# A change to a kernel

A Trainium2 kernel in raw Bass. Each change is traced through the code before it is run; then its result is given, and at the end why.

## The inputs

From the reference program:

~~~python
D_MODEL = 1024
BATCH = 1
SEQ = 256
DEPTH = 2
HEAD_DIM = 64
N_HEADS = D_MODEL // HEAD_DIM
N_HEADS_DIL = (3 * N_HEADS) // 4
N_HEADS_FOX = N_HEADS - N_HEADS_DIL
D_DIL = N_HEADS_DIL * HEAD_DIM
D_FOX = N_HEADS_FOX * HEAD_DIM
D_MIX = D_DIL + D_FOX
D_PROJ = 3 * D_DIL + 3 * D_FOX + N_HEADS_FOX
DILATED_PATTERNS = ((128, 1), (512, 4), (2048, 16))
BLOCK = 128
ROPE_THETA = 10000.0
N_EXPERTS = 16
N_GROUPS = 4
EXPERTS_PER_GROUP = N_EXPERTS // N_GROUPS
TOP_K = 2
D_FF_EXPERT = D_MODEL
DEEPNORM_ALPHA = (2.0 * DEPTH) ** 0.25
DEEPNORM_BETA = (8.0 * DEPTH) ** -0.25
LN_EPS = 1e-5
RMS_EPS = 1e-6
kernel_name = 'hymba_longnet_fox_grouped_moe_deepnorm'
_drawn_inputs = setup_inputs
def setup_inputs(seed: int = 0) -> dict:
    key = jax.random.key(seed)
    ks = jax.random.split(key, 16)
    f32 = jnp.float32
    def nrm(k, shape, scale):
        return jax.random.normal(k, shape, f32) * scale
    x = jax.random.normal(ks[0], (BATCH, SEQ, D_MODEL), f32)
    col_scale = jnp.concatenate([
        jnp.ones((2 * D_DIL,), f32), jnp.full((D_DIL,), DEEPNORM_BETA, f32),
        jnp.ones((2 * D_FOX,), f32), jnp.full((D_FOX,), DEEPNORM_BETA, f32),
        jnp.ones((N_HEADS_FOX,), f32)])
    w_in = nrm(ks[1], (DEPTH, D_MODEL, D_PROJ), D_MODEL ** -0.5) * col_scale
    b_forget = 3.0 + nrm(ks[2], (DEPTH, N_HEADS_FOX), 0.5)
    g_dil = 1.0 + nrm(ks[3], (DEPTH, D_DIL), 0.02)
    g_fox = 1.0 + nrm(ks[4], (DEPTH, D_FOX), 0.02)
    w_out = nrm(ks[5], (DEPTH, D_MIX, D_MODEL), D_MIX ** -0.5 * DEEPNORM_BETA)
    ln1_g = 1.0 + nrm(ks[6], (DEPTH, D_MODEL), 0.02)
    ln1_b = nrm(ks[7], (DEPTH, D_MODEL), 0.02)
    w_router = nrm(ks[8], (D_MODEL, N_EXPERTS), D_MODEL ** -0.5)
    b_router = nrm(ks[9], (N_EXPERTS,), 0.01)
    w_gate = nrm(ks[10], (DEPTH, N_EXPERTS, D_MODEL, D_FF_EXPERT), D_MODEL ** -0.5)
    w_up = nrm(ks[11], (DEPTH, N_EXPERTS, D_MODEL, D_FF_EXPERT), D_MODEL ** -0.5)
    w_down = nrm(ks[12], (DEPTH, N_EXPERTS, D_FF_EXPERT, D_MODEL), D_FF_EXPERT ** -0.5 * DEEPNORM_BETA)
    ln2_g = 1.0 + nrm(ks[13], (DEPTH, D_MODEL), 0.02)
    ln2_b = nrm(ks[14], (DEPTH, D_MODEL), 0.02)
    return {'x': x, 'w_in': w_in, 'b_forget': b_forget, 'g_dil': g_dil, 'g_fox': g_fox,
            'w_out': w_out, 'ln1_g': ln1_g, 'ln1_b': ln1_b, 'w_router': w_router,
            'b_router': b_router, 'w_gate': w_gate, 'w_up': w_up, 'w_down': w_down,
            'ln2_g': ln2_g, 'ln2_b': ln2_b}
def setup_inputs(seed=0):
    import zlib
    import numpy as np
    out = dict(_drawn_inputs(seed))
    spreads = {}
    factors = {'g_fox': 3.08, 'g_dil': 3.034}
    for name, (base, spread) in spreads.items():
        noise = np.random.default_rng([zlib.crc32(name.encode()), seed]).standard_normal(out[name].shape)
        drawn = base * np.exp(spread * noise) if base else spread * noise
        out[name] = __import__('jax').numpy.asarray(drawn.astype(out[name].dtype))
    for name, factor in factors.items():
        out[name] = (out[name] * factor).astype(out[name].dtype)
    return out
~~~

## The kernel

This version passes the check below. Parts that the changes do not touch are left out, as marked.

~~~python
from contextlib import ExitStack
import numpy as np
import concourse.bass as bass
from concourse import mybir
ALU = mybir.AluOpType
ACT = mybir.ActivationFunctionType
AX = mybir.AxisListType
F32 = mybir.dt.float32
I32 = mybir.dt.int32
P = 128
DEPTH, SEQ, D = 2, 256, 1024
HD = 64
N_DIL, N_FOX = 12, 4
# ... lines 14 to 20 left out
TB = SEQ // P
KB = D // P
# ... lines 23 to 27 left out
NEXP, NGRP, EPG = 16, 4, 4
W = 64
T = 32
# ... lines 31 to 35 left out
MOST = NEXP + 2 * SEQ // (W + 1)
ITEMS = MOST + 1
SLOTS = 20
AT_ONCE = 2
EVEN, UP, DOWN, ODD, ODD_UP = 0, 4, 8, 12, 16
TURNS = NEXP + 1
HALF_TURNS = NEXP // 2 + 1
# ... lines 43 to 60 left out
def constants():
# ... lines 62 to 67 left out
    for b in range(TB):
# ... lines 69 to 72 left out
        at = b * P
# ... lines 74 to 96 left out
def lay_out(inputs):
# ... lines 98 to 104 left out
    for c in range(2):
        for i, slot in enumerate(V_SLOT[c]):
            by_slot[slot] = slots_of(values[:, :, c * CH:(c + 1) * CH], 4)[:, i]
    w_in = np.stack([by_slot[i] for i in range(len(by_slot))], 1)
    wf = np.moveaxis(a["w_in"][:, :, ZF:].reshape(DEPTH, KB, P, N_FOX), 1, 2).reshape(DEPTH, P, KB * N_FOX)
    bf = np.broadcast_to(a["b_forget"][:, None], (DEPTH, P, N_FOX))
    gm = np.concatenate([a["g_dil"], a["g_fox"]], 1).reshape(DEPTH, KB, P).transpose(0, 2, 1)
    wr = np.moveaxis(a["w_router"].reshape(KB, P, NEXP), 0, 1).reshape(P, KB * NEXP)
    br = np.broadcast_to(a["b_router"], (P, NEXP))
    ln = np.stack([a["ln1_g"], a["ln1_b"], a["ln2_g"], a["ln2_b"]], 1)
    ln1_by_dim = [a[n].reshape(DEPTH, KB, P).transpose(0, 2, 1) for n in ("ln1_g", "ln1_b")]
    out = {"x": a["x"], "w_in": w_in, "w_out": slots_of(a["w_out"], 2),
           **{n: slots_of(a[n], 2 * AT_ONCE) for n in ("w_gate", "w_up", "w_down")},
           "small": np.concatenate([wf, bf, gm, *ln1_by_dim], 2), "router": np.concatenate([wr, br], 1), "ln": ln,
           "consts": constants()}
    return {n: np.ascontiguousarray(v, dtype=np.float32) for n, v in out.items()}
def build(nc, x, w_in, w_out, w_gate, w_up, w_down, small, router, ln, consts, out):
    with ExitStack() as ctx:
        def sb(name, shape, dt=F32):
            return ctx.enter_context(nc.sbuf_tensor(name, shape, dt))
        def sem(name):
            return ctx.enter_context(nc.semaphore(name))
        ring = sb("ring", [P, SLOTS, 2048])
        wout = ring[:, ODD:ODD + 4, :].rearrange("p s (k n) -> p (s k) n", n=D)
        cst = sb("cst", [P, C_END])
        h = sb("h", [P, TB, D])
        work = sb("work", [P, 5888])
        early_home = ring[:, ODD_UP:ODD_UP + 2, :].rearrange("p s n -> p (s n)")
        late_home = ring[:, ODD_UP + 2:ODD_UP + 4, :].rearrange("p s n -> p (s n)")
# ... lines 134 to 138 left out
        actT = late_home[:, 0:2048].rearrange("p (k s) -> p k s", k=KB)
        fox_bias = late_home[:, 2048:3584].rearrange("p (f s) -> p f s", f=N_FOX)
        sq = late_home[:, 3584:4096].rearrange("p (b s) -> p b s", b=2)
        ln_gb = sb("ln_gb", [P, 2, D])
        params = sb("params", [P, KB * N_FOX + N_FOX + 3 * KB])
        wf = params[:, 0:KB * N_FOX].rearrange("p (k n) -> p k n", n=N_FOX)
        bf = params[:, KB * N_FOX:KB * N_FOX + N_FOX].unsqueeze(1)
        gmix, ln1_g, ln1_b = (params[:, KB * N_FOX + N_FOX + i * KB:KB * N_FOX + N_FOX + (i + 1) * KB]
                              for i in range(3))
        rparams = sb("rparams", [P, KB * NEXP + NEXP])
        wr = rparams[:, 0:KB * NEXP].rearrange("p (k e) -> p k e", e=NEXP)
        br = rparams[:, KB * NEXP:].unsqueeze(1)
# ... lines 151 to 154 left out
        row_inv = sb("row_inv", [P, 2, TB])
        rms = sb("rms", [P, 3, 2, TB])
        stats = sb("stats", [P, TB, 2, 6])
        mv = sb("mv", [P, TB, 2])
        lnt = sb("lnt", [P, 3, TB])
# ... lines 160 to 166 stand in the diff
        wr_tot = sb("wr_tot", [P, 2, NEXP])
        sel = sb("sel", [P, TB, NEXP])
        rank_tab = sb("rank_tab", [P, TB, NEXP])
        gate_tab = sb("gate_tab", [P, TB, NEXP])
        tab = sb("tab", [P, 3, NEXP])
# ... lines 172 to 175 left out
        itab = sb("itab", [P, 2, ITEMS])
        startf = sb("startf", [P, DEPTH + 1])
        start_i = sb("start_i", [P, DEPTH + 1], I32)
        n_i = sb("n_i", [P, DEPTH], I32)
        expert_i = sb("expert_i", [P, DEPTH * ITEMS], I32)
        kind_i = sb("kind_i", [P, DEPTH * ITEMS], I32)
        ended_i = sb("ended_i", [P, (DEPTH + 1) * NEXP], I32)
        v_tok = work[:, 0:2048].rearrange("p (t c) -> p t c", t=TB)
        raw = work[:, 0:2048].rearrange("p (t c) -> p t c", t=TB)
        oT = work[:, 2048:4096].rearrange("p (k s) -> p k s", k=KB)
        qk_raw = work[:, 4096:5120].rearrange("p (b s) -> p b s", b=2)
        turned_sin = work[:, 5120:5632]
        cum_by_head = work[0:N_FOX, 2048:3072].rearrange("p (f s) -> p f s", f=N_FOX)
# ... lines 189 to 197 stand in the diff
        lo = ctx.enter_context(nc.psum_tensor("lo", [P, 4, 512], F32))
        acc = ctx.enter_context(nc.psum_tensor("acc", [P, 4, 512], F32))
        lo_flat = lo[:].rearrange("p b c -> p (b c)")
        acc_tok = acc[:].rearrange("p (t b) c -> p t (b c)", t=TB)
        ident = cst[:, C_ID:C_ID + P]
        alpha_ident = cst[:, C_AID:C_AID + P]
        tri0 = cst[:, C_TRI0:C_TRI0 + SEQ]
        ones = cst[:, C_TRI0 + P:C_TRI0 + 2 * P]
        iota = cst[:, C_IOTA:C_IOTA + SEQ]
# ... lines 207 to 212 stand in the diff
        turned = sem("turned")
        actT_act = sem("actT_act")
        actT_dve = sem("actT_dve")
        forget_z = sem("forget_z")
# ... lines 217 to 243 left out
        proj_done = sem("proj_done")
# ... lines 245 to 255 left out
        plan_ready = sem("plan_ready")
        dve_step = sem("dve_step")
        place_ready, gathered, xg_ready = sem("place_ready"), sem("gathered"), sem("xg_ready")
        gate_half, up_half, down_half = sem("gate_half"), sem("up_half"), sem("down_half")
# ... lines 260 to 262 left out
        down_done, y_ready, scattered = sem("down_done"), sem("y_ready"), sem("scattered")
        passed = sem("passed")
# ... lines 265 to 268 left out
        expert_v = [w.rearrange("l e s p f -> p l e s f") for w in (w_gate, w_up, w_down)]
# ... lines 270 to 273 left out
        def _(sp):
            sp.sem_inc(proj_done, 1)
            def load_small(layer):
                sp.dma_start(params[:], small[bass.ds(layer, 1)].rearrange("l p n -> p (l n)")).then_inc(small_full, 16)
            sp.dma_start(cst[:, C_ID:C_ID + P], consts[:, C_ID:C_ID + P]).then_inc(ident_full, 16)
            sp.dma_start(h[:], x_v).then_inc(x_full, 16)
            matrix_read = ((gate_half, gate_done), (up_half, up_done), (down_half, down_done))
            def load_half(layer, m, expert, first, i):
                s = first + i * AT_ONCE
                src = expert_v[m][:, bass.ds(layer, 1), bass.ds(expert, 1), i, :]
                sp.dma_start(ring[:, s:s + AT_ONCE, :].rearrange("p s n -> p (s n)"),
                             src.rearrange("p l e f -> p (l e f)")).then_inc(ring_full[s], 16)
            def load_first(layer, m, expert, first, turn):
                for i in range(2):
# ... lines 288 to 293 stand in the diff
                    load_half(layer, m, expert, first, i)
            with sp.Fori(0, DEPTH) as l:
                turn = sp.snap(l + 1)
                for s in range(ODD + 4):
                    if s == 2:
                        sp.wait_ge(proj_done, 2 * l + 1)
                        load_small(l)
                    if s == 4:
                        sp.sem_inc(passed, 1)
                        with sp.If(l < 1):
                            sp.dma_start(cst[:, P:C_END], consts[:, P:C_END]).then_inc(const_full, 16)
                            sp.dma_start(rparams[:], router).then_inc(const_full, 16)
                        sp.sem_inc(passed, 1)
                    if s % 4 == 0:
                        read, expert = {EVEN: (gate_done, NEXP - 2), UP: (up_done, NEXP - 2),
                                        DOWN: (down_done, NEXP - 1), ODD: (gate_done, NEXP - 1)}[s]
                        with sp.If(l > 0):
                            items = sp.value_load(ended_i[0:1, bass.ds(l * NEXP + expert, 1)], min_val=1,
                                                  max_val=MOST * DEPTH)
                            sp.wait_ge(read, items)
                            sp.sem_inc(passed, 1)
                    src = (w_in_v[:, bass.ds(l, 1), s, :] if s < ODD else w_out_v[:, bass.ds(l, 1), s - ODD, :])
# ... lines 316 to 325 stand in the diff
                sp.sem_inc(passed, 1)
                def ended(e):
                    return sp.value_load(ended_i[0:1, bass.ds((l + 1) * NEXP + e, 1)], min_val=1, max_val=MOST * DEPTH)
# ... lines 329 to 346 stand in the diff
        @block.gpsimd
        def _(pool):
            def load_norm(layer, which):
                for i in range(2):
                    v = ln[bass.ds(layer, 1), 2 * which + i]
                    pool.dma_start(ln_gb[:, i, :], v.rearrange("l d -> (l d)").partition_broadcast(P)).then_inc(ln_full, 16)
            with pool.Fori(0, DEPTH) as l:
# ... lines 354 to 360 stand in the diff
        def _(pe):
            def turn_block(src, t, release=None):
                for b in range(2):
                    for i in range(4):
                        k = 4 * b + i
                        mm = nc.tensor.transpose(lo[:, 2 * t + b, i * P:(i + 1) * P], src[:, t, k * P:(k + 1) * P],
                                                 ident)
                        if release is not None and k == 0:
                            mm.then_inc(release, 1)
                    mm.then_inc(turned, 1)
            def seed(t):
                for half in range(2):
                    nc.tensor.matmul(acc[:, 2 * t + half, :], alpha_ident, h[:, t, half * 512:(half + 1) * 512],
                                     start=True, stop=False, skip_group_check=True)
            def full_of(s, fulls):
                return fulls[2] if s % AT_ONCE else fulls[DOWN <= s < ODD]
            def values(l, u, ks, fulls, release=None):
                c, t = u // TB, u % TB
                if u >= 1 and ks[0] == 0:
                    pe.wait_ge(v_copied, UNITS * l + u)
                for k in ks:
                    s = V_SLOT[c][k // 4]
                    if t == 0 and k % 4 == 0:
                        pe.wait_ge(ring_full[s], full_of(s, fulls))
                    mm = nc.tensor.matmul(acc[:, 3 if u else 1, :], actT[:, k, t * P:(t + 1) * P],
                                          ring[:, s, (k % 4) * CH:(k % 4 + 1) * CH],
                                          start=(k == 0), stop=(k == KB - 1), skip_group_check=True)
                    if release is not None and k == ks[0]:
                        mm.then_inc(release, 1)
                    if t == 1 and k == 3:
                        mm.then_inc(ring_free[s], 1)
                    if k == KB - 1:
                        mm.then_inc(v_done, 1)
            def queries_keys(l, p, ks, fulls, release=None):
                s = QK_SLOT[p]
                if ks[0] == 0:
# ... lines 397 to 400 left out
                    pe.wait_ge(ring_full[s], full_of(s, fulls))
                for k in ks:
                    for i in range(2):
                        at = k * 2 * P + i * P
                        mm = nc.tensor.matmul(acc[:, 1, i * SEQ:(i + 1) * SEQ], ring[:, s, at:at + P], actT[:, k, :],
                                              start=(k == 0 and i == 0), stop=(k == KB - 1), skip_group_check=True)
                        if release is not None and k == ks[0] and i == 0:
                            mm.then_inc(release, 1)
                if ks[-1] == KB - 1:
# ... lines 410 to 449 left out
            def sum_squares(g):
                for t in range(TB):
                    at = (g * TB + t) * N_FOX
                    mm = nc.tensor.matmul(lo[:, 1, at:at + N_FOX], sq_sum[:, g, t * P:(t + 1) * P], ones[:, 0:N_FOX],
                                          start=(g == 0 and t == 0), stop=True, skip_group_check=True)
                mm.then_inc(ssq_done, 1)
            def mix(l, t, ks, banks, first, last, fulls):
                for k in ks:
                    if t == 0 and k % 2 == 0:
                        pe.wait_ge(ring_full[ODD + k // 2], full_of(ODD + k // 2, fulls))
                    pe.wait_ge(o_copied, PAIRS * l + k + 1)
                    for half in range(2):
                        mm = nc.tensor.matmul(banks[half], oT[:, k, t * P:(t + 1) * P],
                                              wout[:, k, half * 512:(half + 1) * 512],
                                              start=(k == first), stop=(k == last), skip_group_check=True)
                    if t == 1 and k in (1, 3):
                        mm.then_inc(ring_free[ODD + k // 2], 1)
                return mm
            def gather(ks, release=None):
                for k in ks:
                    for t in range(TB):
                        mm = nc.tensor.matmul(lo[:, 2 + k // 4, (k % 4) * P:(k % 4 + 1) * P],
                                              h[:, t, k * P:(k + 1) * P], place_t[:, t],
                                              start=(k % 4 == 0 and t == 0), stop=(t == 1), skip_group_check=True)
                        if release is not None and k == ks[0] and t == 0:
# ... lines 475 to 493 stand in the diff
                        pe.wait_ge(ring_full[gate + i], gate_full)
                        pe.wait_ge(ring_full[up + i], up_full)
# ... lines 496 to 509 stand in the diff
                turn_gates()
                for b in range(4):
                    mm = nc.tensor.transpose(lo[:, 1, b * W:(b + 1) * W], act[0:W, b * P:(b + 1) * P], ident[0:W, 0:W])
# ... lines 513 to 529 stand in the diff
            def scatter_halves(g):
                pe.wait_ge(y_ready, g + 1)
                for t in range(TB):
                    for half in range(2):
                        r = slice(half * W, (half + 1) * W)
                        mm = nc.tensor.matmul(acc[:, 2 * t + half, :], place_gt[r, t * P:(t + 1) * P], y[r, 0:512],
                                              start=False, stop=True, skip_group_check=True)
                mm.then_inc(scattered, 1)
            def narrow_matrix(m, bank, first, full):
                for i in range(4):
                    if i % AT_ONCE == 0:
# ... lines 541 to 550 stand in the diff
                for b in range(4):
                    mm = nc.tensor.transpose(lo[:, 1, b * P:(b + 1) * P], act[:, b * P:(b + 1) * P], ident)
                mm.then_inc(act_turned, 1)
# ... lines 554 to 575 stand in the diff
                for i in range(4):
                    if i % AT_ONCE == 0:
# ... lines 578 to 587 stand in the diff
                                             ident)
                mm.then_inc(act_turned, 1)
                turn_gates()
# ... lines 591 to 604 stand in the diff
                for t in range(TB):
                    for half in range(2):
                        mm = nc.tensor.matmul(acc[:, 2 * t + half, :], place_gt[:, t * P:(t + 1) * P],
                                              y[:, half * 512:(half + 1) * 512],
                                              start=False, stop=True, skip_group_check=True)
                mm.then_inc(scattered, 1)
# ... lines 611 to 618 left out
            def logits(t, ks):
                for k in ks:
                    mm = nc.tensor.matmul(lo[:, 1 - t, 0:NEXP], actT[:, k, t * P:(t + 1) * P],
                                          wr_ln[:, k, :], start=(k == 0), stop=(k == KB - 1), skip_group_check=True)
                if ks[-1] == KB - 1:
                    mm.then_inc(logits_done, 1)
            def forget_gates(l):
                pe.wait_ge(small_full, l * SMALL + SMALL)
                for t in range(TB):
                    for k in range(KB):
                        mm = nc.tensor.matmul(acc[:, 0, t * N_FOX:(t + 1) * N_FOX], actT[:, k, t * P:(t + 1) * P],
                                              wf[:, k, :], start=(t == 0 and k == 0), stop=(k == KB - 1),
# ... lines 631 to 655 left out
            with pe.Fori(0, DEPTH) as l:
                pe.wait_ge(plan_ready, l + 1)
                start = pe.value_load(start_i[0:1, bass.ds(l, 1)], min_val=0, max_val=MOST * DEPTH)
                fulls = (pe.snap(l * (16 * HALF_TURNS) + 16), pe.snap(l * (16 * TURNS) + 16), pe.snap(l * 16 + 16))
                first_half, second_half = range(4), range(4, KB)
                pe.wait_ge(h_ready, 4 * l + 1)
# ... lines 662 to 664 left out
                pe.wait_ge(h_ready, 4 * l + 2)
# ... lines 666 to 671 left out
                for p in range(PAIRS):
# ... lines 673 to 694 left out
                    if p == 7:
                        mix(l, 0, (2, 3), x_banks[0], 0, 5, fulls)
                scores(l, 7)
                turn_probs(l, 6)
                mix(l, 0, (4, 5), x_banks[0], 0, 5, fulls).then_inc(dil_done, 1)
# ... lines 700 to 703 left out
                mix(l, 1, (0, 1), x_banks[1], 0, 5, fulls)
                turn_probs(l, 7)
                mix(l, 1, (2,), x_banks[1], 0, 5, fulls)
                weigh_values(l, 7)
                mix(l, 1, (3,), x_banks[1], 0, 5, fulls)
# ... lines 709 to 711 left out
                mix(l, 0, (6, 7), y_banks[0], 6, 7, fulls).then_inc(proj_done, 1)
                mix(l, 1, (4, 5), x_banks[1], 0, 5, fulls).then_inc(dil_done, 1)
                pe.wait_ge(raw_ready, 2 * l + 1)
                turn_raw(0, (acc[:, 0, :], lo[:, 1, :]), ring_free[ODD + 2])
                mix(l, 1, (6, 7), y_banks[1], 6, 7, fulls).then_inc(proj_done, 1)
# ... lines 717 to 719 left out
                turn_raw(1, y_banks[1], ring_free[ODD + 3])
                logits(0, second_half)
                pe.wait_ge(actT_act, 8 * l + 8)
                logits(1, range(KB))
                for t in range(TB):
                    pe.wait_ge(h_ready, 4 * l + 3 + t)
# ... lines 726 to 735 left out
                turn0 = pe.snap(start + l + 1)
# ... lines 737 to 739 left out
                n = pe.value_load(n_i[0:1, bass.ds(l, 1)], min_val=NEXP, max_val=MOST)
                gather(second_half)
                with pe.Fori(0, n) as j:
                    g = pe.snap(start + j)
                    turn = pe.snap(turn0 + j)
                    expert = pe.value_load(expert_i[0:1, bass.ds(l * ITEMS + j, 1)], min_val=0, max_val=NEXP - 1)
                    kind = pe.value_load(kind_i[0:1, bass.ds(l * ITEMS + j, 1)], min_val=0, max_val=KINDS - 1)
                    odd = pe.snap(expert % 2)
                    full = pe.snap(l * (16 * TURNS) + expert * 16 + 32)
# ... lines 749 to 761 stand in the diff
                                narrow_matrix(0, 0, EVEN, even_full)
                                narrow_matrix(1, 1, UP, even_full)
# ... lines 764 to 770 stand in the diff
                                wide_matrix(1, 2, UP, even_full)
# ... lines 772 to 778 stand in the diff
        def _(a):
            def root(out_ap, in_ap):
                return nc.scalar.activation(out_ap, in_ap, ACT.Sqrt)
            def ln_root_of(l, which, t):
                a.wait_ge(var_ready, 4 * l + 2 * which + t + 1)
                root(lnt[:, 1, t:t + 1], lnt[:, 0, t:t + 1]).then_inc(ln_root, 1)
            def copy_turned(l, use, t, banks):
                for b, bank in enumerate(banks):
                    a.wait_ge(turned, 8 * l + 4 * use + 2 * t + b + 1)
                    nc.scalar.copy(actT[:, 4 * b:4 * b + 4, t * P:(t + 1) * P], bank.rearrange("p (k s) -> p k s", k=4)
# ... lines 789 to 831 left out
            with a.Fori(0, DEPTH) as l:
                a.wait_ge(plan_ready, l + 1)
# ... lines 834 to 867 left out
                a.wait_ge(gathered, a.snap(2 * start + 2 * l + 2))
# ... lines 869 to 871 left out
                a.wait_ge(plan_ready, l + 2)
                a.sem_inc(passed, 1)
                n = a.value_load(n_i[0:1, bass.ds(l, 1)], min_val=NEXP, max_val=MOST)
                with a.Fori(0, n) as j:
                    g = a.snap(start + j)
                    kind = a.value_load(kind_i[0:1, bass.ds(l * ITEMS + j, 1)], min_val=0, max_val=KINDS - 1)
                    with a.If(kind < TINY_KINDS):
                        a.wait_ge(gate_done, g + 1)
                        nc.scalar.activation(silu[0:W, 0:512], lo[W:P, 0, :], ACT.Silu).then_inc(silu_done, 1)
                        a.wait_ge(act_turned, g + 1)
                        nc.scalar.copy(act_t[:, 0:4 * W], lo[:, 1, 0:4 * W]).then_inc(act_t_ready, 1)
                    with a.Else():
                        with a.If(kind < NARROW_KINDS):
                            a.wait_ge(gate_done, g + 1)
                            nc.scalar.activation(silu[:, 0:512], lo[:, 0, :], ACT.Silu).then_inc(silu_done, 1)
                            a.wait_ge(act_turned, g + 1)
                            nc.scalar.copy(act_t[:, 0:512], lo[:, 1, :]).then_inc(act_t_ready, 1)
# ... lines 889 to 900 left out
        def _(v):
# ... lines 902 to 908 left out
            def norm_stats(l, which, t, src):
# ... lines 910 to 912 left out
                v.sem_inc(passed, 1)
                step(nc.vector.bn_aggr(mv[:, t, :], stats[:, t].rearrange("p a b -> p (a b)")))
                nc.vector.tensor_scalar(lnt[:, 0, t:t + 1], mv[:, t, 1:2], LN_EPS, None, ALU.add).then_inc(var_ready, 1)
            def norm_apply(l, which, t, src):
# ... lines 917 to 921 left out
                nc.vector.scalar_tensor_tensor(out=h[:, t, :], in0=h[:, t, :], scalar=lnt[:, 2, t:t + 1],
                                               in1=ln_gb[:, 1, :], op0=ALU.mult, op1=ALU.add).then_inc(h_ready, 1)
# ... lines 924 to 933 left out
            def take_totals():
                at = P + SEQ
# ... lines 936 to 966 left out
            def rope(l, p):
# ... lines 968 to 971 left out
                for q in range(4):
                    to, at = slice(32 * q, 32 * q + 32), slice(32 * (q ^ 1), 32 * (q ^ 1) + 32)
# ... lines 974 to 982 left out
            def mean_squares(l, g):
                v.wait_ge(ssq_done, 2 * l + g + 1)
                at = g * TB * N_FOX
# ... lines 986 to 1011 left out
            def copy_gathered(turn, half):
                v.wait_ge(gathered, turn * 2 + half + 1)
# ... lines 1014 to 1023 left out
            nc.vector.memset(itab[:], 0.0).then_inc(plan_ready, 1)
            v.wait_ge(x_full, 16)
            nc.vector.memset(nsub[:], 0.0).then_inc(h_ready, 1)
            nc.vector.memset(tab[:], 0.0).then_inc(h_ready, 1)
            with v.Fori(0, DEPTH) as l:
                base[0] = v.snap(l * DVE_STEPS)
                v.wait_ge(plan_ready, l + 1)
# ... lines 1031 to 1050 left out
                for p in range(PAIRS):
# ... lines 1052 to 1054 left out
                    if p == 1:
                        v.wait_ge(spread_done, l + 1)
                        for f in range(N_FOX):
                            at = (f % 2) * SEQ
# ... lines 1059 to 1075 left out
                v.sem_inc(dil_taken, 1)
# ... lines 1077 to 1079 left out
                for t in range(TB):
                    v.wait_ge(proj_done, 2 * l + t + 2)
# ... lines 1082 to 1085 left out
                    if t == 0:
                        v.wait_ge(dil_done, 2 * l + 2)
                        for half, bank in enumerate((acc[:, 1, :], lo[:, 0, :])):
                            at = slice(half * 512, (half + 1) * 512)
# ... lines 1090 to 1118 left out
                lower = pscratch[:, 512:512 + NEXP * NEXP].rearrange("p (e f) -> p e f", e=NEXP)
# ... lines 1120 to 1126 left out
                for t in range(TB):
                    nc.vector.tensor_scalar(place_t[:, t, 0:W], iota[:, 0:W], rank_tab[:, t, 0:1], None, ALU.is_equal)
                v.wait_ge(counts_done, l + 1)
                step(nc.vector.tensor_scalar(wide_shift[:], lo[:, 1, 0:1], W + 0.5, float(W), ALU.is_gt,
                                             ALU.mult))
                for t in range(TB):
                    op = nc.vector.tensor_scalar(place_t[:, t, W:P], iota[:, 0:W], wide_shift[:],
                                                 rank_tab[:, t, 0:1], ALU.add, ALU.is_equal)
                op.then_inc(place_ready, 1)
                turn0 = v.snap(start + l + 1)
                count = lo[:, 1, 0:NEXP]
                over = pscratch[:, 0:96].rearrange("p (e i) -> p e i", e=NEXP)
# ... lines 1139 to 1141 left out
                weighed = pscratch[:, 96:384].rearrange("p (a e i) -> p a e i", a=3, e=NEXP)
# ... lines 1143 to 1147 left out
                own = l * ITEMS
                step(nc.vector.tensor_reduce(n_f[:], nsub[:], AX.X, ALU.add))
                nc.vector.tensor_scalar(kind_i[:, bass.ds(own, 1)], tab[:, 0, 0:1], float(FIRST_TINY), None, ALU.add)
                nc.vector.tensor_copy(n_i[:, bass.ds(l, 1)], n_f[:]).then_inc(first_ready, 1)
                upto = pscratch[:, 768:768 + NEXP * NEXP].rearrange("p (e f) -> p e f", e=NEXP)
                step(nc.vector.tensor_tensor(upto, lower, nsub[:].unsqueeze(1).to_broadcast([P, NEXP, NEXP]),
                                             ALU.mult))
                step(nc.vector.tensor_reduce(begin_end[:, 1], upto, AX.X, ALU.add))
# ... lines 1156 to 1162 stand in the diff
                    [P, ITEMS, 2 * NEXP]), ALU.mult))
                ended = pscratch[:, 0:ITEMS * NEXP].rearrange("p (i e) -> p i e", i=ITEMS)
                nc.vector.tensor_tensor(ended, begin_end[:, 1].unsqueeze(1).to_broadcast([P, ITEMS, NEXP]),
                                        count_i.to_broadcast([P, ITEMS, NEXP]), ALU.is_lt)
                step(nc.vector.tensor_reduce(itab[:, 1], here, AX.X, ALU.add))
                step(nc.vector.tensor_reduce(itab[:, 0], ended, AX.X, ALU.add))
                rest = slice(1, ITEMS)
                nc.vector.tensor_scalar(expert_i[:, bass.ds(own + 1, ITEMS - 1)], itab[:, 0, rest], NEXP - 1.0, None,
                                        ALU.min)
                nc.vector.tensor_scalar(kind_i[:, bass.ds(own + 1, ITEMS - 1)], itab[:, 1, rest], float(FIRST_TINY), None,
                                        ALU.add)
                nc.vector.tensor_scalar(ended_i[:, bass.ds((l + 1) * NEXP, NEXP)], begin_end[:, 1], startf[:, bass.ds(l, 1)], None,
                                        ALU.add)
                step(nc.vector.tensor_tensor(startf[:, bass.ds(l + 1, 1)], startf[:, bass.ds(l, 1)],
                                             begin_end[:, 1, NEXP - 1:NEXP], ALU.add))
                nc.vector.tensor_copy(start_i[:, bass.ds(l + 1, 1)], startf[:, bass.ds(l + 1, 1)]
                                      ).then_inc(plan_ready, 1)
# ... lines 1180 to 1185 left out
                v.wait_ge(plan_ready, l + 2)
                v.wait_ge(gathered, turn0 * 2)
                v.sem_inc(passed, 1)
                n = v.value_load(n_i[0:1, bass.ds(l, 1)], min_val=NEXP, max_val=MOST)
                with v.Fori(0, n) as j:
                    g = v.snap(start + j)
                    turn = v.snap(turn0 + j)
                    at = v.snap(l * ITEMS + j)
                    kind = v.value_load(kind_i[0:1, bass.ds(at, 1)], min_val=0, max_val=KINDS - 1)
                    place_gates(v.value_load(expert_i[0:1, bass.ds(at, 1)], min_val=0, max_val=NEXP - 1), kind)
                    place_tokens(v.value_load(expert_i[0:1, bass.ds(at + 1, 1)], min_val=0, max_val=NEXP - 1),
                                 v.value_load(kind_i[0:1, bass.ds(at + 1, 1)], min_val=0, max_val=KINDS - 1))
                    v.wait_ge(up_done, g + 1)
                    v.wait_ge(silu_done, g + 1)
                    v.sem_inc(passed, 1)
                    with v.If(kind < TINY_KINDS):
                        nc.vector.tensor_tensor(act[0:W, 0:512], lo[0:W, 0, :], silu[0:W, 0:512], ALU.mult
                                                ).then_inc(act_ready, 1)
                        copy_gates(g)
                        copy_gathered(turn, 0)
                        v.wait_ge(down_done, g + 1)
                        nc.vector.tensor_copy(y[:, 0:512], lo[:, 0, :]).then_inc(y_ready, 1)
                        copy_gathered(turn, 1)
                    with v.Else():
                        with v.If(kind < NARROW_KINDS):
                            nc.vector.tensor_tensor(act[:, 0:512], lo[:, 1, :], silu[:, 0:512], ALU.mult
                                                    ).then_inc(act_ready, 1)
                            copy_gates(g)
                            copy_gathered(turn, 0)
                            v.wait_ge(down_done, g + 1)
                            nc.vector.tensor_copy(y[:, 0:512], lo[:, 0, :]).then_inc(y_ready, 1)
                        with v.Else():
                            for half in range(2):
                                at = slice(half * 512, (half + 1) * 512)
# ... lines 1220 to 1223 left out
                            v.wait_ge(down_done, g + 1)
# ... lines 1225 to 1247 left out
~~~

## The check

Each version is built for the chip and then run in the instruction-level simulator with its race detector on. The run must end, and the outputs must be finite and agree with the reference within bounds. A version can fail by a data race, a semaphore race, a deadlock, NaN or inf, wrong values, a read of memory that it has not written, or a refusal by the build. The simulator fills memory that was never written with NaN and refuses most reads of bytes that still belong to an earlier tile.

## Change 1, to the kernel above

~~~diff
--- before.py
+++ after.py
@@ -160,7 +160,7 @@
         rt = sb("rt", [P, 6, TB, NEXP])
         r8 = sb("r8", [P, 6, 8])
         r2 = sb("r2", [P, 5, TB])
-        pscratch = work[:, 2048:4096]
+        pscratch, pscratch2 = work[:, 1024:2048], work[:, 4096:5120]
         cmp = pscratch[:, 0:512].rearrange("p (a b) -> p a b", a=2)
         wr_ln = sb("wr_ln", [P, KB, NEXP])
         wr_sum = sb("wr_sum", [P, 2, NEXP])
@@ -189,9 +189,10 @@
         zflat = work[:]
         xg = zflat[:, 0:1024].rearrange("p (k s) -> p k s", k=KB)
         silu = zflat[:, 1024:2048]
-        act = zflat[:, 2048:3072]
-        act_t = zflat[:, 3072:4096]
-        y = zflat[:, 4096:5120]
+        act = silu
+        act_t = zflat[:, 4096:5120]
+        y = act_t
+        even_down = (zflat[:, 2048:4096], ln_gb[:].rearrange("p a d -> p (a d)"))
         place_gt = zflat[:, 5120:5376]
         place_tg = zflat[:, 5376:5632].rearrange("p (t s) -> p t s", t=TB)
         place_t = zflat[:, 5632:5888].rearrange("p (t s) -> p t s", t=TB)
@@ -207,6 +208,7 @@
         places = cst[:, C_PLACES:C_PLACES + KINDS * P]
         x_full, ident_full, const_full = sem("x_full"), sem("ident_full"), sem("const_full")
         ring_full = [sem(f"ring_full{i}") for i in range(SLOTS)]
+        even_down_full = sem("even_down_full")
         small_full, ln_full, out_full = sem("small_full"), sem("ln_full"), sem("out_full")
         ring_free = [sem(f"ring_free{i}") for i in range(SLOTS)]
         h_ready = sem("h_ready")
@@ -288,6 +290,9 @@
                     for free in ring_free[first + i * AT_ONCE:first + (i + 1) * AT_ONCE]:
                         sp.wait_ge(free, turn)
                     load_half(layer, m, expert, first, i)
+            def load_even_down(layer, expert, i):
+                src = expert_v[2][:, bass.ds(layer, 1), bass.ds(expert, 1), 0, i * 2048:(i + 1) * 2048]
+                sp.dma_start(even_down[i], src.rearrange("p l e f -> p (l e f)")).then_inc(even_down_full, 16)
             def load_matrix(layer, m, expert, first, items):
                 for i in range(2):
                     sp.wait_ge(matrix_read[m][i], items)
@@ -316,10 +321,17 @@
                     sp.dma_start(ring[:, s, :], src.rearrange("p l n -> p (l n)")).then_inc(ring_full[s], 16)
                 load_first(l, 0, 0, EVEN, turn)
                 load_first(l, 1, 0, UP, turn)
-                load_first(l, 2, 0, DOWN, turn)
+                for i in range(2):
+                    for free in ring_free[DOWN + i * AT_ONCE:DOWN + (i + 1) * AT_ONCE]:
+                        sp.wait_ge(free, turn)
+                    load_half(l, 2, 1 - i, DOWN, i)
                 load_first(l, 0, 1, ODD, turn)
                 sp.wait_ge(ssq_done, 2 * l + 2)
                 load_half(l, 1, 1, ODD_UP, 0)
+                sp.wait_ge(proj_done, 2 * l + 3)
+                load_even_down(l, 0, 0)
+                sp.wait_ge(h_ready, 4 * l + 4)
+                load_even_down(l, 0, 1)
                 sp.wait_ge(logits_done, 2 * l + 2)
                 load_half(l, 1, 1, ODD_UP, 1)
                 sp.wait_ge(plan_ready, l + 2)
@@ -329,18 +341,32 @@
                 def gate_up(e, odd, items):
                     load_matrix(l, 0, e, ODD if odd else EVEN, items)
                     load_matrix(l, 1, e, ODD_UP if odd else UP, items)
+                def down_first(e, odd, items):
+                    sp.wait_ge(down_half, items)
+                    if odd:
+                        load_half(l, 2, e, DOWN, 0)
+                    else:
+                        load_even_down(l, e, 0)
+                        load_even_down(l, e, 1)
+                def down_second(e, items):
+                    sp.wait_ge(down_done, items)
+                    load_half(l, 2, e, DOWN, 1)
                 with sp.Fori(0, NEXP // 2 - 2) as j:
                     for i in range(2):
                         items = ended(2 * j + i)
-                        gate_up(sp.snap(2 * j + i + 2), i, items)
-                        load_matrix(l, 2, sp.snap(2 * j + i + 1), DOWN, items)
+                        e = sp.snap(2 * j + i + 2)
+                        gate_up(e, i, items)
+                        down_second(sp.snap(2 * j + i + 1), items)
+                        down_first(e, i, items)
                 items = ended(NEXP - 4)
                 gate_up(NEXP - 2, 0, items)
-                load_matrix(l, 2, NEXP - 3, DOWN, items)
+                down_second(NEXP - 3, items)
+                down_first(NEXP - 2, 0, items)
                 items = ended(NEXP - 3)
-                load_matrix(l, 2, NEXP - 2, DOWN, items)
+                down_second(NEXP - 2, items)
                 gate_up(NEXP - 1, 1, items)
-                load_matrix(l, 2, NEXP - 1, DOWN, ended(NEXP - 2))
+                down_first(NEXP - 1, 1, items)
+                down_second(NEXP - 1, ended(NEXP - 2))
             sp.wait_ge(h_ready, 2 + 4 * DEPTH)
             sp.dma_start(out_v, h[:]).then_inc(out_full, 16)
             sp.wait_ge(out_full, 16)
@@ -354,7 +380,11 @@
                 pool.wait_ge(h_ready, 4 * l + 2)
                 pool.sem_inc(passed, 1)
                 load_norm(l, 0)
-                pool.wait_ge(h_ready, 4 * l + 4)
+                pool.wait_ge(plan_ready, l + 2)
+                pool.sem_inc(passed, 1)
+                items = pool.value_load(ended_i[0:1, bass.ds((l + 1) * NEXP + NEXP - 2, 1)], min_val=1,
+                                        max_val=MOST * DEPTH)
+                pool.wait_ge(down_half, items)
                 pool.sem_inc(passed, 1)
                 load_norm(l, 1)
         @block.tensor
@@ -475,19 +505,28 @@
                             mm.then_inc(release, 1)
                     if k % 4 == 3:
                         mm.then_inc(gathered, 1)
-            def halves(bank, lhsT, s, kk, start, stop):
+            def halves(bank, lhsT, slot, kk, start, stop):
                 for half in range(2):
                     at = kk * D + half * 512
-                    mm = nc.tensor.matmul(lo[half * W:(half + 1) * W, bank, :], lhsT, ring[:, s, at:at + 512],
+                    mm = nc.tensor.matmul(lo[half * W:(half + 1) * W, bank, :], lhsT, slot[:, at:at + 512],
                                           start=start, stop=stop, skip_group_check=True)
                 return mm
             def turn_gates():
                 for t in range(TB):
                     mm = nc.tensor.transpose(lo[:, 3, t * P:(t + 1) * P], place_tg[:, t], ident)
                 mm.then_inc(placeT_done, 1)
-            def quarter(at, bank, lhsT, s, col, start, stop):
-                return nc.tensor.matmul(lo[at * T:(at + 1) * T, bank, :], lhsT, ring[:, s, col:col + 512],
+            def quarter(at, bank, lhsT, slot, col, start, stop):
+                return nc.tensor.matmul(lo[at * T:(at + 1) * T, bank, :], lhsT, slot[:, col:col + 512],
                                         start=start, stop=stop, skip_group_check=True)
+            def down_by_halves(products, odd, full, even_full, odd_full):
+                with pe.If(odd < 1):
+                    pe.wait_ge(even_down_full, even_full)
+                    products(even_down, 0).then_inc(down_half, 1)
+                with pe.Else():
+                    pe.wait_ge(ring_full[DOWN], odd_full)
+                    products((ring[:, DOWN, :], ring[:, DOWN + 1, :]), 0).then_inc(down_half, 1)
+                pe.wait_ge(ring_full[DOWN + 2], full)
+                products((ring[:, DOWN + 2, :], ring[:, DOWN + 3, :]), 2).then_inc(down_done, 1)
             def tiny_gate_up(gate, up, gate_full, up_full):
                 for i in range(4):
                     if i % AT_ONCE == 0:
@@ -496,14 +535,14 @@
                     for kk in range(2):
                         k = 2 * i + kk
                         x_k, col, ends = xg[:, k, 0:T], kk * D, (k == 0, k == KB - 1)
-                        quarter(2, 0, x_k, gate + i, col, *ends)
-                        last_gate = quarter(3, 0, x_k, gate + i, col + 512, *ends)
-                        quarter(0, 0, x_k, up + i, col, *ends)
-                        last_up = quarter(1, 0, x_k, up + i, col + 512, *ends)
+                        quarter(2, 0, x_k, ring[:, gate + i, :], col, *ends)
+                        last_gate = quarter(3, 0, x_k, ring[:, gate + i, :], col + 512, *ends)
+                        quarter(0, 0, x_k, ring[:, up + i, :], col, *ends)
+                        last_up = quarter(1, 0, x_k, ring[:, up + i, :], col + 512, *ends)
                     if i % AT_ONCE:
                         last_gate.then_inc((gate_half, gate_done)[i // AT_ONCE], 1)
                         last_up.then_inc((up_half, up_done)[i // AT_ONCE], 1)
-            def tiny_item(full, g, turn):
+            def tiny_item(downs, g, turn):
                 pe.wait_ge(place_ready, turn + 1)
                 gather(range(3))
                 pe.wait_ge(act_ready, g + 1)
@@ -513,17 +552,17 @@
                 mm.then_inc(act_turned, 1)
                 gather(range(3, 4))
                 pe.wait_ge(act_t_ready, g + 1)
-                for s in range(4):
-                    if s % AT_ONCE == 0:
-                        pe.wait_ge(ring_full[DOWN + s], full)
-                    for half in range(2):
-                        for kk in range(2):
-                            f = 2 * s + kk
-                            at = (f % 4) * W + (f // 4) * T
-                            mm = quarter(2 * half + kk, 0, act_t[:, at:at + T], DOWN + s, kk * D + half * 512,
-                                         s == 0, s == 3)
-                    if s % AT_ONCE:
-                        mm.then_inc((down_half, down_done)[s // AT_ONCE], 1)
+                def products(slots, first):
+                    for i, slot in enumerate(slots):
+                        s = first + i
+                        for half in range(2):
+                            for kk in range(2):
+                                f = 2 * s + kk
+                                at = (f % 4) * W + (f // 4) * T
+                                mm = quarter(2 * half + kk, 0, act_t[:, at:at + T], slot, kk * D + half * 512,
+                                             s == 0, s == 3)
+                    return mm
+                down_by_halves(products, *downs)
                 pe.wait_ge(placeT_ready, g + 1)
                 gather(range(4, KB))
                 scatter_halves(g)
@@ -541,10 +580,10 @@
                         pe.wait_ge(ring_full[first + i], full)
                     for kk in range(2):
                         k = 2 * i + kk
-                        mm = halves(bank, xg[:, k, 0:W], first + i, kk, k == 0, k == KB - 1)
+                        mm = halves(bank, xg[:, k, 0:W], ring[:, first + i, :], kk, k == 0, k == KB - 1)
                     if i % AT_ONCE:
                         mm.then_inc(((gate_half, gate_done), (up_half, up_done))[m][i // AT_ONCE], 1)
-            def narrow_item(full, g, turn):
+            def narrow_item(downs, g, turn):
                 pe.wait_ge(place_ready, turn + 1)
                 gather(range(3))
                 pe.wait_ge(act_ready, g + 1)
@@ -554,22 +593,21 @@
                 turn_gates()
                 gather(range(3, 4))
                 pe.wait_ge(act_t_ready, g + 1)
-                for s in range(4):
-                    if s % AT_ONCE == 0:
-                        pe.wait_ge(ring_full[DOWN + s], full)
-                    for kk in range(2):
-                        f = 2 * s + kk
-                        at = (f % 4) * P + (f // 4) * W
-                        mm = halves(0, act_t[:, at:at + W], DOWN + s, kk, f == 0, f == KB - 1)
-                    if s % AT_ONCE:
-                        mm.then_inc((down_half, down_done)[s // AT_ONCE], 1)
+                def products(slots, first):
+                    for i, slot in enumerate(slots):
+                        for kk in range(2):
+                            f = 2 * (first + i) + kk
+                            at = (f % 4) * P + (f // 4) * W
+                            mm = halves(0, act_t[:, at:at + W], slot, kk, f == 0, f == KB - 1)
+                    return mm
+                down_by_halves(products, *downs)
                 pe.wait_ge(placeT_ready, g + 1)
                 gather(range(4, KB))
                 scatter_halves(g)
-            def wide_product(bank, lhsT, s, kk, start, stop):
+            def wide_product(bank, lhsT, slot, kk, start, stop):
                 for half in range(2):
                     at = kk * D + half * 512
-                    mm = nc.tensor.matmul(lo[:, bank + half, :], lhsT, ring[:, s, at:at + 512],
+                    mm = nc.tensor.matmul(lo[:, bank + half, :], lhsT, slot[:, at:at + 512],
                                           start=start, stop=stop, skip_group_check=True)
                 return mm
             def wide_matrix(m, bank, first, full):
@@ -578,10 +616,10 @@
                         pe.wait_ge(ring_full[first + i], full)
                     for kk in range(2):
                         k = 2 * i + kk
-                        mm = wide_product(bank, xg[:, k, :], first + i, kk, k == 0, k == KB - 1)
+                        mm = wide_product(bank, xg[:, k, :], ring[:, first + i, :], kk, k == 0, k == KB - 1)
                     if i % AT_ONCE:
                         mm.then_inc(((gate_half, gate_done), (up_half, up_done))[m][i // AT_ONCE], 1)
-            def wide_item(full, g, turn):
+            def wide_item(downs, g, turn):
                 pe.wait_ge(act_ready, g + 1)
                 for b in range(KB):
                     mm = nc.tensor.transpose(lo[:, b // 4, (b % 4) * P:(b % 4 + 1) * P], act[:, b * P:(b + 1) * P],
@@ -591,14 +629,13 @@
                 pe.wait_ge(place_ready, turn + 1)
                 gather(range(4))
                 pe.wait_ge(act_t_ready, g + 1)
-                for s in range(4):
-                    if s % AT_ONCE == 0:
-                        pe.wait_ge(ring_full[DOWN + s], full)
-                    for kk in range(2):
-                        f = 2 * s + kk
-                        mm = wide_product(0, act_t[:, f * P:(f + 1) * P], DOWN + s, kk, f == 0, f == KB - 1)
-                    if s % AT_ONCE:
-                        mm.then_inc((down_half, down_done)[s // AT_ONCE], 1)
+                def products(slots, first):
+                    for i, slot in enumerate(slots):
+                        for kk in range(2):
+                            f = 2 * (first + i) + kk
+                            mm = wide_product(0, act_t[:, f * P:(f + 1) * P], slot, kk, f == 0, f == KB - 1)
+                    return mm
+                down_by_halves(products, *downs)
                 pe.wait_ge(placeT_ready, g + 1)
                 gather(range(4, KB))
                 pe.wait_ge(y_ready, g + 1)
@@ -749,13 +786,14 @@
                     even_full = pe.snap(l * (16 * HALF_TURNS) + expert * 8 + 32)
                     odd_full = pe.snap(l * (16 * HALF_TURNS) + expert * 8 + 24)
                     odd_up_full = pe.snap(l * (16 * (HALF_TURNS - 1)) + expert * 8 + 8)
+                    downs = (odd, full, pe.snap(l * (32 * (HALF_TURNS - 1)) + expert * 16 + 32), odd_full)
                     pe.wait_ge(xg_ready, turn)
                     with pe.If(kind < TINY_KINDS):
                         with pe.If(odd < 1):
                             tiny_gate_up(EVEN, UP, even_full, even_full)
                         with pe.Else():
                             tiny_gate_up(ODD, ODD_UP, odd_full, odd_up_full)
-                        tiny_item(full, g, turn)
+                        tiny_item(downs, g, turn)
                     with pe.Else():
                         with pe.If(kind < NARROW_KINDS):
                             with pe.If(odd < 1):
@@ -764,7 +802,7 @@
                             with pe.Else():
                                 narrow_matrix(0, 0, ODD, odd_full)
                                 narrow_matrix(1, 1, ODD_UP, odd_up_full)
-                            narrow_item(full, g, turn)
+                            narrow_item(downs, g, turn)
                         with pe.Else():
                             with pe.If(odd < 1):
                                 wide_matrix(0, 0, EVEN, even_full)
@@ -772,7 +810,7 @@
                             with pe.Else():
                                 wide_matrix(0, 0, ODD, odd_full)
                                 wide_matrix(1, 2, ODD_UP, odd_up_full)
-                            wide_item(full, g, turn)
+                            wide_item(downs, g, turn)
                     pe.wait_ge(plan_ready, l + 2)
                     pe.sem_inc(passed, 1)
         @block.scalar
@@ -1156,7 +1194,7 @@
                 step(nc.vector.scalar_tensor_tensor(out=begin_end[:, 0], in0=begin_end[:, 1], scalar=1.0, in1=nsub[:],
                                                     op0=ALU.add, op1=ALU.subtract))
                 count_i = iota[:, 0:ITEMS].unsqueeze(2)
-                here = pscratch[:, 1024:1024 + ITEMS * 2 * NEXP].rearrange("p (i e) -> p i e", i=ITEMS)
+                here = pscratch2[:, 0:ITEMS * 2 * NEXP].rearrange("p (i e) -> p i e", i=ITEMS)
                 step(nc.vector.tensor_tensor(here, begin_end[:].rearrange("p a e -> p (a e)").unsqueeze(1).to_broadcast(
                     [P, ITEMS, 2 * NEXP]), count_i.to_broadcast([P, ITEMS, 2 * NEXP]), ALU.is_equal))
                 step(nc.vector.tensor_tensor(here, here, tab[:, 0:2].rearrange("p a e -> p (a e)").unsqueeze(1).to_broadcast(
~~~

### Trace

1. The hunks in order.
- `pscratch` moves from `work[:, 2048:4096]` to `work[:, 1024:2048]`, plus `pscratch2 = work[:, 4096:5120]`.
- `act` becomes `silu`, `act_t` becomes work columns 4096:5120, and `y` becomes `act_t`. `even_down` is work columns 2048:4096 plus all of `ln_gb`.
- A semaphore `even_down_full` and a helper `load_even_down` are added on SP.
- The initial DOWN load puts expert 1's first half in slots 8-9 and expert 0's second half in slots 10-11. Two even loads follow, behind `proj_done` and `h_ready`.
- The SP expert loop is split into `down_first` and `down_second`.
- Pool's second `load_norm` now waits on `plan_ready` and `down_half`.
- The PE products take slot views, and `down_by_halves` chooses `even_down` or ring slots 8-9 for the first half. `downs` carries the counts.
- `here` moves to `pscratch2`.

2. Sizes. MOST = 16 + 512 // 65 = 23, so ITEMS = 24. In `pscratch` (1024 columns) `lower` ends at 768, `upto` at 1024, and `ended` takes 24*16 = 384. `here` takes 24*32 = 768 of 1024. The `even_down` views are each 2048 columns (`ln_gb` is 2*1024), and the source slice `i * 2048:(i + 1) * 2048` of a two-slot row matches. All fit.

3. Does the new scratch collide with live data? `raw[:, 1]` is columns 1024:2048, and its last printed reader is `turn_raw(1, ...)`, which PE issues before `logits(0, second_half)`. The Trainium skill says matmuls complete in program order, so a DVE wait on `logits_done` would cover it; that wait is in left-out lines. On the other side, ACT writes `silu` and `act_t` only after `a.wait_ge(plan_ready, l + 2)`, while the scratch reductions precede the instruction that increments `plan_ready`. The printed part closes.

4. Is `act = silu` safe? `tensor_tensor(act[0:W, 0:512], lo[0:W, 0, :], silu[0:W, 0:512], ALU.mult)` now has output equal to its second input, element for element, with one PSUM input. ACT's next write to `silu` waits `gate_done` of the next item, which PE posts after the transposes that read `act`. For `y = act_t`, DVE writes y after `v.wait_ge(down_done, g + 1)`, when the down products have read `act_t`. ACT's next `act_t` write waits the next `act_turned`, behind the scatter that reads y in PE order. Closed.

5. Are the two homes of `even_down` free? Columns 2048:4096 hold `oT`, whose printed readers are the `mix` calls. `proj_done` starts at 1 from SP and gains 2 a layer, so `sp.wait_ge(proj_done, 2 * l + 3)` needs the last `mix(l, 1, (6, 7), ...)`: 3 in layer 0, 5 in layer 1. `ln_gb` is read by `norm_apply`; `h_ready` is 2 before the loop, then 3 and 4 after the first norm, so `4 * l + 4` covers both. Pool reloads `ln_gb` only after `down_half` reaches the item total through expert 14, the last even expert. `ended_i` is read there after `plan_ready` reaches l + 2. Closed.

6. Do the expert loads keep their order? SP at j=0, i=0: items = ended(0), gate and up of expert 2, second half of expert 1 after `down_done`, first halves of expert 2 into `even_down` after `down_half`. At i=1: items = ended(1), second half of expert 2, first half of expert 3 into slots 8-9. At j=5, i=1: e = 13. The tail loads 14 (even), then 15 into slots 8-9, then 15's second half after ended(14). Each overwrite follows the last read of the same place.

7. Do the expert waits match the counts in layer 0?
- `even_down_full`: 32 per even expert. The wait is expert*16 + 32, so expert 0 needs 32, expert 2 needs 64, expert 14 needs 256. A layer adds 256 = 32 * (HALF_TURNS - 1). Both DMAs of a pair must land to reach the value, and the next pair is issued only after that item's `down_half`. No partial count can meet it.
- `ring_full[10]`: one `w_in` load and 16 expert loads, 17 * 16 = 272 a layer. Expert 0 needs 32. Matches.
- `ring_full[8]`: one `w_in` load and odd experts 1, 3, ..., 15, so 9 loads, 144 a layer. `odd_full` gives 32 for expert 1, 88 + 24 = 112 for expert 11, 144 for expert 15. Matches, and with l = 1 the offset 144 is right.

8. Slot 8's turn count per layer has dropped from 17 to 9. Who else waits on `ring_full[8]`? The `w_in` consumers do, through `pe.wait_ge(ring_full[s], full_of(s, fulls))` in `values` and `queries_keys`. The function is `return fulls[2] if s % AT_ONCE else fulls[DOWN <= s < ODD]`, and for s = 8 the comparison 8 <= 8 < 12 is true, so it takes `fulls[1]`, which is `l * (16 * TURNS) + 16`. No hunk touches either line.
- Layer 0: the wait is 16, and the `w_in` DMA of slot 8 supplies 16. It passes.
- Layer 1: the wait is 272 + 16 = 288. After layer 0 the count is 144; the `w_in` DMA of layer 1 raises it to 160.

9. Can anything lift 160 to 288 while PE waits? The next increment of `ring_full[8]` is `load_half(l, 2, 1 - i, DOWN, i)` at i = 0, behind `sp.wait_ge(free, turn)` on `ring_free[8]` with turn = 2. In layer 0 that slot was released once; the printed release in `values` is `mm.then_inc(ring_free[s], 1)` after PE's use of the slot, and the query-key release sits in left-out lines. Even if that one expert load were let through, the count would be 176. The remaining seven odd loads need `down_half` counts from layer 1's items, which PE reaches only after its projections. 288 is therefore unreachable.

10. Is slot 8 certainly consumed this way? SP loads all s < ODD = 12 from `w_in`, and `V_SLOT` supplies two slots for each of two column halves while `QK_SLOT` supplies one for each pair. The exact map is in left-out lines, but both kinds of consumer use the same `full_of`, at t == 0 and k % 4 == 0 or at ks[0] == 0. With eight pairs (p == 7 is the last printed pair index) the 4 + 8 slots are the twelve. Slot 8 is met either way.

11. Slot 10 also takes `fulls[1]` and still has 17 loads a layer, so its wait stays right; slots 9 and 11 use the l * 16 + 16 count of their own `w_in` loads, which the half loads never increment.

12. Weighing: the aliasing in steps 3 to 5 shows no earlier fault in its printed lines, and layer 0 can finish. In layer 1 PE stops for ever at `ring_full[8] >= 288` with at most 176 available; SP, ACT and DVE then wait on PE. This holds on every schedule. The forecast is a hang.

Verdict before the run: it deadlocks (chance of passing: 3 in 100).

### Result

The version deadlocked.

~~~text
DeadlockException: Deadlock detected!
simulate(): machine quiescent with 37 timeline(s) still parked — deadlock:
  Core 0: PE waits for SP, SP waits for PE.
  The program has branches, so an instruction said to be still to come may never run.
  Core 0: PE is stuck at I-855 (Matmult, kernel.py:435): ring_full8 (Sem111) is 160 and must be >= 288. SP I-191 (DMACopy, kernel.py:321) adds 16 on each pass of its loop, and SP is stuck in that loop at I-268; 3 more instructions would add to it.
  Core 0: SP is stuck at I-268 (DMA
~~~

## Trying a fix

Step 8 found it: `full_of` gives slot 8 `fulls[1]`, the 288 in PE's line, against a `ring_full8` of 160. The line about SP is cut. Slot 8 needs `fulls[0]`, 144 a layer; slot 10 keeps `fulls[1]`. Both kinds of consumer use `full_of`, so one line mends them.

~~~diff
--- before.py
+++ after.py
@@ -404,5 +404,5 @@
                                      start=True, stop=False, skip_group_check=True)
             def full_of(s, fulls):
-                return fulls[2] if s % AT_ONCE else fulls[DOWN <= s < ODD]
+                return fulls[2] if s % AT_ONCE else fulls[s == DOWN + AT_ONCE]
             def values(l, u, ks, fulls, release=None):
                 c, t = u // TB, u % TB
~~~

In layer 1 slot 8 now waits for 144 + 16 = 160, exactly what the `w_in` load brings. Slots 9, 10, 11 and the even slots outside 8 to 11 keep their counts. No memory or increment is added. The remaining risk is a fault that the hang hid: layer 1 reusing `work` or `ln_gb` through left-out lines. The printed orderings at the layer boundary look closed, so a pass is likely. Chance of passing: 86 in 100.

The patched version passed the check.

The pass confirms that slot 8's layer 1 wait was the only fault the check meets, and that the hang hid no other; the patched version was not run on a chip. The patch cures the count: it adds no ordering and gives up no part of the change. The wait still requires layer 1's `w_in` load. The printed lines show no other wait left with slot 8's old count.

## Why change 1 failed

The rule: a wait for at least a count can pass only if the increments ordered before it, or free to run beside it, reach that count. `full_of` is shared by slots with different loads a layer, so its choice must follow each slot's own loads. Before the change slots 8 and 10 both took 17, which made `DOWN <= s < ODD` right. A chip would hang too, on any schedule: the Trainium skill's page "Debugging Trainium Hangs" names unsatisfiable semaphore waits as a cause.

The trace in hindsight. Steps 8 and 9 decided it: the wait that layer 1 cannot meet, and SP behind PE. The message confirms both values and the cycle.

Step 10 rested on left-out slot maps, and the message settles that slot 8 is waited on. Step 9 leaned on a release partly in left-out lines; its bound of 176 does not depend on where exactly SP stops. Step 3 left DVE's `logits_done` wait open; the patched version's pass shows no fault there in the simulator. Steps 4 to 7 hold for layer 1 as well, as far as that run tests them.

To carry over. When a change alters how many DMAs a loop trip sends to one slot, recompute every wait on that slot's semaphore for the first trip and for later ones, including helpers that the diff does not touch.
